# A change to a kernel

A Trainium2 kernel in raw Bass. Each change is traced through the code before it is run; then its result is given, and at the end why.

## The inputs

From the reference program:

~~~python
D_MODEL = 1024
BATCH = 1
SEQ = 256
DEPTH = 1
RWKV_HEADS = 8
RWKV_HEAD_DIM = 64
RWKV_WIDTH = RWKV_HEADS * RWKV_HEAD_DIM
DECAY_LORA = 64
ICLR_LORA = 64
GN_EPS = 64e-5
ATT_HEADS = 8
ATT_HEAD_DIM = 64
ATT_WIDTH = ATT_HEADS * ATT_HEAD_DIM
KV_LATENT = 128
IDX_HEADS = 8
IDX_HEAD_DIM = 64
TOPK_MAX = 256
Q_BLOCK = 128
NUM_BUCKETS = 32
MAX_DISTANCE = 128
NORM_EPS = 1e-6
COL_SIZES = (RWKV_WIDTH, RWKV_WIDTH, RWKV_WIDTH, DECAY_LORA, ICLR_LORA, RWKV_WIDTH,
             ATT_WIDTH, KV_LATENT, ATT_WIDTH, IDX_HEADS * IDX_HEAD_DIM, IDX_HEAD_DIM, IDX_HEADS,
             D_MODEL, D_MODEL)
N_SHIFT = 3 * RWKV_WIDTH + DECAY_LORA + ICLR_LORA
N_IN = sum(COL_SIZES)
CHUNK = 64
HG_HEADS = 8
HG_DK = 128
HG_DV = D_MODEL // HG_HEADS
HG_KW = HG_HEADS * HG_DK
HG_VW = HG_HEADS * HG_DV
FOX_HEADS = 8
FOX_DH = 128
FOX_W = FOX_HEADS * FOX_DH
MEM_LEN = 256
MEM_HEADS = 4
MEM_DH = D_MODEL // MEM_HEADS
D_FF = 2816
N_BRANCH = 2
EPS = 1e-6
IN_COLS = sum(IN_SPLITS)
def setup_inputs(seed=0):
    out = dict(first_inputs(seed))
    for name, value in second_inputs(seed + 1).items():
        if name != "x":
            out[name + "_2"] = value
    return out
def setup_inputs(seed=0):
    import zlib
    import numpy as np
    out = dict(_drawn_inputs(seed))
    spreads = {}
    factors = {'ada_b': 3.415,
     'norm_g': 3.047,
     'w2': 6.171,
     'k_k': 37.719,
     'k_a': 4.816,
     'lnx_g': 21.274,
     'lnx_b': 46.533,
     'kv_norm_g': 8.0,
     'rel_bias': 4.063,
     'b_gate_2': 8.0,
     'ffn2_pre_g_2': 3.097,
     'ffn2_post_g_2': 4.234}
    for name, (base, spread) in spreads.items():
        noise = np.random.default_rng([zlib.crc32(name.encode()), seed]).standard_normal(out[name].shape)
        drawn = base * np.exp(spread * noise) if base else spread * noise
        out[name] = __import__('jax').numpy.asarray(drawn.astype(out[name].dtype))
    for name, factor in factors.items():
        out[name] = (out[name] * factor).astype(out[name].dtype)
    return out
~~~

## The kernel

This version passes the check below. Parts that the changes do not touch are left out, as marked.

~~~python
import math
from contextlib import ExitStack
import numpy as np
import concourse.bass as bass
from concourse import mybir
F32 = mybir.dt.float32
F32R = mybir.dt.float32r
U32 = mybir.dt.uint32
ALU = mybir.AluOpType
ACT = mybir.ActivationFunctionType
AX = mybir.AxisListType
P = 128
NRAW, NHL = 4, 3
# ... lines 14 to 57 left out
class Engine:
# ... lines 59 to 61 left out
    def __call__(self, fn, *waits, inc=True, cost=0.1):
        if self.serial and self.n:
            waits += (self.last(),)
        self.wait(*waits)
# ... lines 66 to 71 left out
    def wait(self, *waits):
        for w in waits:
            for sem, v in (w if isinstance(w, list) else [w]):
                if v > self.seen.get(sem.name, 0):
                    self.seen[sem.name] = v
                    self.ops.append((None, (sem, v)))
                    self.t = max(self.t, self.when.get((sem.name, v), 0.0))
    def last(self):
        return (self.sem, self.n)
# ... lines 81 to 90 left out
class Loader:
    def __init__(self):
        self.q, self.count = Engine(None, False), {}
    def __call__(self, out, in_, sem, *waits):
        self.q.wait(*waits)
        self.q.ops.append((lambda e: e.dma_start(out, in_), (sem, 16)))
        self.count[sem.name] = self.count.get(sem.name, 0) + 16
# ... lines 98 to 100 left out
def program(nc, I, consts, vecs, out):
    Engine.when.clear()
    ctx = ExitStack()
    with ctx:
# ... lines 105 to 114 left out
        V, A, G, T = (Engine(sem(n), s) for n, s in
                      [("s_vec", True), ("s_act", True), ("s_pool", True), ("s_pe", False)])
        load = Loader()
# ... lines 118 to 121 left out
        s_misc = sem("s_misc")
        s_out = sem("s_out")
        NC = CON["hot"][0]
        con = glob("con", [P, NC])
# ... lines 126 to 131 left out
        row = glob("row", [P, 1024])
        st = glob("st", [P, 16])
        PS = [ctx.enter_context(nc.psum_tensor(f"ps{i}", [P, 512], F32)) for i in range(8)]
        free = [[] for _ in range(8)]
# ... lines 136 to 150 left out
        def enter():
            f = fence()
            for e in (V, A, G):
                e.wait(f)
# ... lines 155 to 158 left out
        def tt(E, o, a, b, op, *w):
            return E(lambda e: e.tensor_tensor(o, a, b, op), *w, cost=elementwise(E, o))
        def ts(E, o, a, s1, s2, op0, op1, *w):
            if op1 is None:
                return E(lambda e: e.tensor_scalar(o, a, s1, None, op0), *w, cost=elementwise(E, o))
            return E(lambda e: e.tensor_scalar(o, a, s1, s2, op0, op1), *w, cost=elementwise(E, o))
        def stt(o, a, s, b, op0, op1, *w):
            return V(lambda e: e.scalar_tensor_tensor(out=o, in0=a, scalar=s, in1=b, op0=op0, op1=op1), *w,
                     cost=elementwise(V, o))
        def act(o, a, f, *w, **kw):
            return A(lambda e: e.activation(o, a, f, **kw), *w, cost=elementwise(A, o))
        def recip(o, a, *w):
            return V(lambda e: e.reciprocal(o, a), *w, cost=0.1 + 0.0064 * width(o))
        def cp(E, o, a, *w):
            if E is A:
                return act(o, a, ACT.Copy, *w)
            return E(lambda e: e.tensor_copy(o, a), *w, cost=elementwise(E, o))
# ... lines 176 to 187 left out
        def split_tiles(dst, src, *w):
            for f in range(src.shape[1]):
                hi, lo = (q[:, f, :] for q in dst.p)
# ... lines 191 to 195 left out
        WAIT = "wait"
# ... lines 197 to 236 left out
        def do(fn):
            tasks.append(fn)
# ... lines 239 to 242 left out
        def tmslabs(w, cols, fn, half=None, skew=False):
# ... lines 244 to 259 left out
        def prefetch():
            while ring["fetched"] < len(slabs):
                i = ring["fetched"]
                parts, shape, _ = slabs[i]
# ... lines 264 to 268 left out
                dst = view(raw[i % NRAW], shape)
# ... lines 270 to 273 left out
        def split_ahead(upto):
            while ring["split"] < min(upto, len(slabs)):
                i = ring["split"]
                if not slabs[i][2]:
# ... lines 278 to 284 left out
                    hi_tok[i] = cp(A, h[:, 0:n], r[:, 0:n], dma_tok[i], *[use_tok[j] for j in before])
                    lo_tok[i] = tt(G, l[:, 0:n], r[:, 0:n], h[:, 0:n], ALU.subtract, hi_tok[i])
                    prefetch()
                ring["split"] += 1
        def take(E=None):
# ... lines 290 to 293 left out
            if slabs[i][2]:
                E.wait(dma_tok[i])
                return view(raw[i % NRAW], slabs[i][1])
            T.wait(hi_tok[i], lo_tok[i])
            c = place[i] % NHL
            return view(whi[c], slabs[i][1]), view(wlo[c], slabs[i][1])
        def give(E=T, n=1):
            for i in range(ring["taken"] - n, ring["taken"]):
                use_tok[i] = E.last()
        def run_tasks():
            prefetch()
            for t in tasks:
                for _ in t() or ():
                    advance()
        def rms_rows(src, n, col, junk, *w, eps=0):
# ... lines 309 to 311 left out
            a = act(r, r, ACT.Sqrt, scale=1.0 / n, bias=C("eps", eps, 1))
            return recip(r, r, a)
        class Ready:
            def __init__(self, hi, lo):
                self.p, self.tok = (hi, lo), [[] for _ in range(hi.shape[1])]
        h_ = Ready(*hT)
        def norm(xn, tmp, src, g, *w, dst=h_, bias=None, scale=None, scaled=True):
            scale = scale or (lambda f: vcol(g, f))
            def rstd(t, junk):
                r = st[:, t:t + 1]
                act(junk, src[:, t, :], ACT.Square, w[t], accum_out=r)
                a = act(r, r, ACT.Sqrt, scale=1.0 / 1024, bias=C("eps", 0, 1))
                return recip(r, r, a)
            v = list(w)
            if scaled:
                for t in range(2):
                    q = rstd(t, xn[:, t, :])
                    a = act(xn[:, t, 512:1024], src[:, t, 512:1024], ACT.Copy, q, scale=st[:, t:t + 1])
                    q = ts(V, xn[:, t, 0:512], src[:, t, 0:512], st[:, t:t + 1], None, ALU.mult, None)
                    v[t] = [q, a]
                    yield
                src_ = xn
            else:
                src_ = src
            bs = [bank("side") for _ in range(4)]
            for t in range(2):
                for f in range(8):
                    b = bs[f // 2]
                    o = (f % 2) * 256 + t * 128
                    k = tr(PS[b][:, o:o + 128], src_[:, t, f * 128:f * 128 + 128], free[b], v[t], inc=True)
            for f0 in range(0, 8, 2):
                b = bs[f0 // 2]
                if bias is None:
                    for f in (f0, f0 + 1):
                        a = act(dst.p[0][:, f, :], PS[b][:, (f - f0) * 256:(f - f0) * 256 + 256], ACT.Copy, k, scale=scale(f))
                for f in (f0, f0 + 1):
                    i = PS[b][:, (f - f0) * 256:(f - f0) * 256 + 256]
                    hi, lo = dst.p[0][:, f, :], dst.p[1][:, f, :]
                    if bias is None:
# ... lines 351 to 358 stand in the diff
                yield
            if not scaled:
                for t in range(2):
                    rstd(t, xn[:, t, :])
        def run(gen):
            for _ in gen:
                pass
        row_free = [[]]
        x_tok = [None, None]
        def load_row(name, c0=0):
            a = I[name]
            if len(a.shape) == 2:
                a = a.rearrange("a n -> (a n)")
# ... lines 372 to 391 stand in the diff
        def tm_out(key, lhs, khs, evac, kind="main", nk=8):
            if khs[0] == 0:
                tm_banks[key] = [bank(kind), bank(kind)]
            bs = tm_banks[key]
            w = []
            for t in range(2):
                for i, kh in enumerate(khs):
                    if t == 0:
                        w.append(take())
                    hi, lo = w[i]
                    for k in range(2):
                        kk = 2 * kh + k
                        l = [z[:, kk, t * 128:t * 128 + 128] for z in lhs.p]
                        m = mm3(PS[bs[t]][:, :], l, (hi[:, k, :], lo[:, k, :]), kk == 0, kk == nk - 1,
                                *(free[bs[t]] if kk == 0 else []), lhs.tok[kk], inc=(k == 1))
# ... lines 407 to 416 left out
        def fm_tiles(n, rhs, evac, nk=8, kind="main", hold=False):
            per = 8 // nk
            for j0 in range(0, n, 2):
                b = bank(kind)
                w = min(2, n - j0)
                for j in range(j0, j0 + w):
                    if j % per == 0:
                        held[0] = take()
                    hi, lo = held[0]
                    c0 = (j % per) * 128
                    for k in range(nk):
                        m = mm3(PS[b][:, (j - j0) * 256:(j - j0) * 256 + 256], (hi[:, k, c0:c0 + 128], lo[:, k, c0:c0 + 128]),
# ... lines 429 to 438 left out
        def attention(bufs, heads, logits, mask, vt, nkt, outp):
            z, pt, red = bufs
            pt_free = []
            for g in range(0, len(heads), 4):
                for t in range(2):
                    n = 128 * nkt[t]
                    for h0 in range(0, 4, 2):
                        b = bank("side")
                        T.wait(free[b])
# ... lines 448 to 451 left out
                        if m is None:
                            v = cp(V, z[t][:, h0:h0 + 2, :], i, k, pt_free)
                        else:
                            v = tt(V, z[t][:, h0:h0 + 2, :], i, m.unsqueeze(1).broadcast_to([P, 2, n]), ALU.add, k, pt_free)
# ... lines 456 to 460 left out
                    for h in range(4):
                        a = act(zt[:, h, :], zt[:, h, :], ACT.Exp, v, bias=red[:, t, 0, h:h + 1],
# ... lines 463 to 466 left out
                    for h0 in range(0, 4, 4 // nkt[t]):
# ... lines 468 to 473 left out
                        o = pt[:, h0:h0 + nh, 0:nkt[t], t * 128:t * 128 + 128]
                        i = PS[b][:, :].rearrange("p (j k q) -> p j k q", j=nh, k=nkt[t])
                        c = cp(V, o, i, m, pt_free)
                        free[b] = [c]
                    yield
                for j in range(4):
                    h = heads[g + j]
                    b = bank("side")
                    if nkt[0] == 2:
                        mm(PS[b][:, 0:256], vt(h, 0), pt[:, j, 0, :], True, False, c, free[b])
                        m = mm(PS[b][:, 0:256], vt(h, 1), pt[:, j, 1, :], False, True, inc=True)
                    else:
                        mm(PS[b][:, 0:256], vt(h, 0), pt[:, j, 0, :], True, False, c, free[b])
                        m = mm(PS[b][:, 128:256], vt(h, 1), pt[:, j, 1, 128:256], False, True, inc=True)
                    free[b] = [outp(h, PS[b][:, 0:256], m)]
                    yield
                pt_free = [m]
        t_vec = load(vec[:, :], vecs, s_vecs)
        for e in (V, A):
            e.wait(t_vec)
        first = {}
# ... lines 495 to 502 stand in the diff
        qq = B1("qq", [P, 8, 256])
        qT, qiT = qq[:, 0:4, :], qq[:, 4:8, :]
        kiT = B1("kiT", [P, 256])
        lat = B1("lat", [P, 2, 128])
        latT = B1("latT", [P, 256])
# ... lines 508 to 514 left out
        DSA = {}
        for n, sh in [("qabs", [P, 8, 256]), ("hk0", [P, 8, 128]), ("hk1", [P, 8, 256]), ("sc0", [P, 128]),
                      ("sc1", [P, 256]), ("wk0", [P, 128]), ("wk1", [P, 256]), ("rl", [P, 2, 2, 256]),
                      ("top", [P, 8]), ("olT", [P, 2, 256]), ("z0", [P, 4, 128]), ("red", [P, 2, 3, 4])]:
            DSA[n] = B1(n, sh)
        small = {}
        def load_small():
            load(w2a2[0:64, :], I["w2"].rearrange("a r n -> (a r) n"), s_misc)
            load(w2a2[64:128, :], I["a2"].rearrange("a r n -> (a r) n"), s_misc)
            load(wukT[:, :, :], I["w_uk"], s_misc)
            load(wuv[:, :], I["w_uv"].rearrange("a c h d -> (a c) (h d)"), s_misc)
            load(kvg[:, :], I["kv_norm_g"].broadcast_to([P, 128]), s_misc)
            load(hot[:, :], consts[0:32, NC:NC + 384], s_misc)
            small["t"] = load(relb[:, :], I["rel_bias"], s_misc)
        def distance_bias():
            b = bank("side")
# ... lines 531 to 545 stand in the diff
        hot = M1("hot", [32, 384])
        biasv = row[0:8, 512:896]
        hsc = M1("hsc", [P, 8])
        S = M1
        a = act(cs[:, :], vcol("c", 0, 8), ACT.Sigmoid)
# ... lines 551 to 561 stand in the diff
                for k in range(4):
                    kk = 4 * kh + k
                    if pe:
                        for f in range(2):
                            m = mm(PS[2 + f][:, j:j + 1], w[:, k, f * 128:f * 128 + 128], cs[:, kk:kk + 1], kk == 0, kk == 7,
                                   cs_tok, inc=True)
                    elif kk == 0:
                        v = ts(V, o, w[:, 0, :], cs[:, 0:1], None, ALU.mult, None, acc_free[z])
                    else:
                        v = stt(o, w[:, k, :], cs[:, kk:kk + 1], o, ALU.mult, ALU.add)
                give(T if pe else V)
# ... lines 573 to 579 stand in the diff
            if j == 7:
                mv, bv = (q.rearrange("p (j f) -> p j f", f=2) for q in (mod[:, 0:16], vcol("ada_b", 0, 16)))
                for f in range(2):
                    free[2 + f] = [tt(V, mv[:, :, f], PS[2 + f][:, 0:8], bv[:, :, f], ALU.add, m)]
                stt(hsc[:, :], mod[:, 8:16], 1.0, vcol("norm_g", 0, 8), ALU.add, ALU.mult)
        def ada_slabs(j):
            for kh in range(2):
                slab([(None, ada[512 * kh:512 * kh + 512, 256 * j:256 * j + 256].rearrange("(k p) n -> p k n", p=P))], (4, 256), True)
            tasks.append((lambda: ada_cols(j)) if j < 8 else lambda: gate_rows(j))
        def gate_rows(j):
            b = bank("main")
            for kh in range(2):
                w = take(T)
                for k in range(4):
                    kk = 4 * kh + k
# ... lines 595 to 598 left out
                give(T)
            o = row[:, 256 * j - 2048:256 * j - 1792]
            free[b] = [tt(V, o, PS[b][:, 0:256], o, ALU.add, m, row_tok[0])]
            row_free[0] = free[b]
            yield
        for j in range(8):
# ... lines 605 to 614 stand in the diff
                do(lambda: next(first["n"]))
        do(lambda: (ada_sum(5), ada_sum(7)))
        def first_norm():
            run(first["n"])
            distance_bias()
        do(first_norm)
        w_in = I["w_in"].rearrange("a r n -> (a r) n")
        RW = [None]
        SC = [None]
        R = {}
        def open_rwkv():
# ... lines 626 to 642 left out
        do(open_rwkv)
        def shifted(t0):
            def evac(j0, p, m):
# ... lines 646 to 648 left out
                a = cp(A, u, p, m, R.get(("u", z), []))
                tt(V, d[:, :, 1:256], u[:, :, 0:255], u[:, :, 1:256], ALU.subtract, a)
                v = ts(V, d[:, :, 0:1], u[:, :, 0:1], -1.0, None, ALU.mult, None)
                for j in range(n):
                    f = t0 + j0 + j
                    v = stt(R["rkv"][:, f, :], d[:, j, :], vcol("shift_mu", f), u[:, j, :], ALU.mult, ALU.add)
                R["u", z] = [v]
                R["tok"] = v
                return a
            return evac
# ... lines 659 to 664 stand in the diff
            r, k, v_, wa = R["rkv"][:, 0:4, :], R["rkv"][:, 4:8, :], R["rkv"][:, 8:12, :], R["rkv"][:, 12, :]
            AR, bt, kt, c, lw, a, kkn = (R[n] for n in ("AR", "bt", "kt", "c", "lw", "a", "kkn"))
            sq = kt
            t = act(wa[0:64, :], wa[0:64, :], ACT.Tanh, R["tok"])
            for dst, p0, cb in ((lw, 0, "w0"), (a, 64, "a0")):
                for f in range(0, 4, 2):
# ... lines 671 to 674 left out
                    for j in range(2):
                        q = act(dst[:, f + j, :], PS[b][:, j * 256:j * 256 + 256], ACT.Sigmoid, m, bias=vcol(cb, f + j))
                    free[b] = [q]
                yield
            for f in range(4):
                s = act(sq[:, f, :], k[:, f, :], ACT.Square, scale=vcol("k_k", f))
            for f in range(4):
                ts(V, kkn[:, f, :], k[:, f, :], vcol("k_k", f), None, ALU.mult, None)
# ... lines 683 to 688 left out
            ts(V, lw[:, :, :], lw[:, :, :], -math.exp(-0.5), None, ALU.mult, None, q)
            for f in range(4):
                V(lambda e, f=f: e.tensor_tensor_scan(c[:, f, :], C("reset"), lw[:, f, :], 0.0, ALU.mult, ALU.add), cost=0.35)
            yield
            for f in range(4):
                ts(V, bt[:, f, :], bt[:, f, :], 1e-12, None, ALU.max, None, n)
# ... lines 695 to 697 left out
            for f in range(4):
                ts(V, bt[:, f, :], a[:, f, :], -1.0, vcol("k_a", f), ALU.add, ALU.mult)
            stt(k, bt[:, :, :], 1.0, k, ALU.add, ALU.mult)
            yield
            cv = c[:, :, :].rearrange("p f (c t) -> p (f c) t", c=2)
            cp(V, R["mid"][:, :], cv[:, :, 63])
# ... lines 704 to 706 left out
            v = tt(V, R["esc"][:, :], c[:, :, 127], mid[:, :, 1], ALU.add)
# ... lines 708 to 712 left out
            a2 = act(kt[:, :, :], c[:, :, :], ACT.Exp, scale=-1.0)
            tt(V, bt[:, :, :], kkn[:, :, :], a[:, :, :], ALU.mult)
            stt(ARv[:, :, 0, :], ARv[:, :, 0, :], -1.0, kkn[:, :, :].rearrange("p f (c t) -> p (f c) t", c=2),
# ... lines 716 to 719 left out
            while not R.get("r and v"):
                yield WAIT
            sq = kkn
            for f in range(4):
                v = stt(sq[:, f, :], r[:, f, :], vcol("r_k", f), k[:, f, :], ALU.mult, ALU.mult, R["tok"])
# ... lines 725 to 740 left out
            for e in (V, A, G):
                e.wait(m2, V.last(), A.last(), G.last())
# ... lines 743 to 753 left out
        def rwkv_heads(z):
# ... lines 755 to 772 left out
            def half(buf, n, l, c):
# ... lines 774 to 778 left out
            for f in (z, z + 2):
# ... lines 780 to 804 left out
                for l in range(1, 7):
# ... lines 806 to 808 left out
                    x_tok = cp(A, halves(X1, l, 0), all_out(b, l), m, z_tok)
# ... lines 810 to 908 left out
        def sig_fm(dst, t0, bias=None):
# ... lines 910 to 916 left out
        def ki_cols():
# ... lines 918 to 921 left out
            hi, lo = held[0]
# ... lines 923 to 929 left out
        def ckv_cols():
            hi, lo = take()
# ... lines 932 to 941 left out
        def dsa():
            A.wait(DSA["t_hk"])
# ... lines 944 to 955 left out
            for h in (0, 1, 4, 5):
# ... lines 957 to 961 left out
                qa_tok = act(qabs[:, h:h + 3:2, :], PS[b][:, :].rearrange("p (j t) -> p j t", j=2), ACT.Copy, m, scale=0.125)
# ... lines 963 to 965 left out
            for t in range(2):
                n = 128 * (t + 1)
                for h in (0, 1, 4, 5):
# ... lines 969 to 977 left out
                    for j in range(2):
                        if h + j == 0:
                            v = ts(V, sc[t][:, :], r[:, 0, :], wi[:, t, 0:1], None, ALU.mult, None, a)
                        else:
                            v = stt(sc[t][:, :], r[:, j, :], wi[:, t, h + 2 * j:h + 2 * j + 1], sc[t][:, :], ALU.mult, ALU.add, a)
# ... lines 983 to 985 left out
                tt(V, s[:, n - 128:n], s[:, n - 128:n], C("causal"), ALU.add)
# ... lines 987 to 992 left out
                ts(V, w[:, :], w[:, :], -2.0e38, NEG, ALU.is_ge, ALU.mult)
                tt(V, w[:, n - 128:n], w[:, n - 128:n], C("causal"), ALU.add)
            while not R.get("za zb"):
                yield WAIT
            def logits(h, t, o):
                n = 128 * (t + 1)
                mm(o, qabs[:, h, t * 128:t * 128 + 128], latT[:, 0:n], True, False, lat_tok, qa_tok, DSA["t_hk"])
                return mm(o, C("flip"), hk[t][:, h, :], False, True, inc=True)
            ol_free = [[], []]
            def outp(h, p, m):
                a = cp(A, olT[:, h % 2, :], p, m, ol_free[h % 2])
# ... lines 1004 to 1010 left out
            yield from attention(([DSA["z0"], rl[:, :, :, :].rearrange("p a b k -> p (a b) k")],
                                  qq[:, :, :].rearrange("p (j k) t -> p j k t", k=2), DSA["red"]),
# ... lines 1013 to 1018 left out
        gtm = gab[:, :, :].rearrange("p f t -> p (f t)").rearrange("p (t n) -> p t n", t=2)
        def gate_cols(n):
            def evac(t, p, m):
                return act(gtm[:, t, 512 * n:512 * n + 512], p, ACT.Sigmoid, m)
            tmslabs(w_in, [(3912 + 512 * n, 512)], lambda kh: tm_out(f"g{n}", h_, kh, evac))
        beside(*g_r, g_rw)
# ... lines 1025 to 1030 stand in the diff
        fmslab(w_in, 3776, 128, lambda: None)
        fmslab(w_in, 3840, 128, ki_cols)
        do(lambda: R.update({"dsa in": V.last()}))
        beside(*g_r, g_rw, g_ds)
        for j in range(2):
            col(1664 + 256 * j, lambda j=j: fm_tiles(2, h_, silu_fm(za, 2 * j)))
        for j in range(2):
            col(2816 + 256 * j, lambda j=j: fm_tiles(2, h_, silu_fm(zb, 2 * j)))
        do(lambda: R.update({"za zb": True}))
        do(lambda: (row_free[0].append(DSA["t_hk"]), load_row("ada_b", 2048)))
# ... lines 1041 to 1045 left out
        def finish_a():
            v = V.last()
            SC[0].close()
            RW[0].close()
            for e in (A, G):
                e.wait(v)
# ... lines 1052 to 1055 left out
            R["final_g"] = load(za[:, :, :].rearrange("p f t -> p (f t)"),
                                I["final_g"].rearrange("(a n) -> a n", a=1).broadcast_to([P, 1024]), s_misc,
                                V.last(), A.last(), G.last())
            first["x"] = load(x[:, :, :], I["x"].rearrange("a (t p) d -> p (a t) d", p=P), s_const, R["ya"])
        do(finish_a)
        beside(g_ds)
        def branch(tag, w, lhs, evac, half=None, skew=False):
            wv = w.rearrange("a r n -> (a r) n")
            nk = wv.shape[0] // 128
            for n in range(2):
                tmslabs(wv, [(512 * n, 512)],
                        lambda kh, n=n: tm_out(f"{tag}{n}", lhs(), kh, lambda t, p, m: evac(n, t, p, m), nk=nk),
                        half if n == 0 else None, skew and n == 1)
# ... lines 1069 to 1073 left out
        def second_branch(g, ready):
            def evac(n, t, p, m):
                o = g()[:, t, 1024 + 512 * n:1536 + 512 * n]
                k = tt(V, o, o, p, ALU.mult, m)
                ready[n, t] = tt(V, o, o, g()[:, t, 512 * n:512 * n + 512], ALU.add)
                return k
            return evac
        def to_h(g, ready, me):
            g = g()
            for n in range(2):
                for t in range(2):
# ... lines 1085 to 1092 left out
                    hi, lo = (q[:, 4 * n:4 * n + 4, t * 128:t * 128 + 128] for q in hT)
                    a = cp(A, hi, p, m)
                    free[b] = [tt(V, lo, p, hi, ALU.subtract, a)]
                    for f in range(4 * n, 4 * n + 4):
                        h_.tok[f] = (h_.tok[f] if t else []) + [a, V.last()]
# ... lines 1098 to 1101 left out
        def finish_b():
            split_tiles(YA["b"], zb[:, :, :], V.last())
            early_sqrt()
        do(finish_b)
# ... lines 1106 to 1109 left out
        do(lambda: advance_past(g_t, 2))
        def wo_evac(n, t, p, m):
            gate = row[:, 512 * n:512 * n + 512]
            y = gtm[:, t, 512 * n:512 * n + 512]
            k = tt(V, y, p, gate, ALU.mult, m)
            row_free[0] = [k]
            o = x[:, t, 512 * n:512 * n + 512]
            x_tok[t] = tt(V, o, o, y, ALU.add, first["x"])
            return k
        branch("wo", I["w_o"], lambda: h_, wo_evac, half=g_t, skew=True)
        def after_block1():
            for t in range(2):
                v = x_tok[t]
                r = st[:, t:t + 1]
                act(gab[:, 4 * t:4 * t + 4, :].rearrange("p f t -> p (f t)"), x[:, t, :], ACT.Square, v, accum_out=r)
                a = act(r, r, ACT.Sqrt, scale=1.0 / 1024, bias=C("eps", 0, 1))
                recip(r, r, a)
                x_tok[t] = stt(x[:, t, :], x[:, t, :], r, za[:, :, :].rearrange("p f t -> p (f t)"), ALU.mult, ALU.mult,
# ... lines 1128 to 1131 left out
        do(after_block1)
        def ffn(tag, w_in_, w_down, pre, post_row):
            wv = w_in_.rearrange("a r n -> (a r) n")
            wd = w_down.rearrange("a r n -> (a r) n")
            L = {}
            def start():
                S = L["S"] = Scope()
# ... lines 1139 to 1145 stand in the diff
                run(norm(L["yg"], None, x, pre, *x_tok, scaled=False))
                L["r"] = V.last()
            do(start)
            def turn_over():
                if L["pend"] is None:
                    return
                u, v = L["pend"]
                z = u % 2
                b = bank("side")
                for j in range(2):
                    for t in range(2):
                        m = tr(PS[b][:, j * 256 + t * 128:j * 256 + t * 128 + 128], L["ac"][:, z, t, j * 128:j * 128 + 128],
                               v, free[b], inc=True)
                L["acfree"] = [m]
                p = PS[b][:, :].rearrange("p (j t) -> p j t", j=2)
                hi, lo = (q[:, 2 * u:2 * u + 2, :] for q in L["aT"])
                a = cp(A, hi, p, m)
                free[b] = [tt(V, lo, p, hi, ALU.subtract, a)]
                L["pend"] = None
            for u in range(11):
                def evac(t, p, m, u=u):
                    r = st[:, t:t + 1]
                    a = act(L["sg"][:, t, :], p[:, 0:256], ACT.Silu, m, L["r"], scale=r)
                    v = stt(L["ac"][:, u % 2, t, :], p[:, 256:512], r, L["sg"][:, t, :], ALU.mult, ALU.mult, a,
                            L.get("acfree", []))
                    if t == 1:
                        L["pend2"] = (u, v)
                    return v
                def unit(khs, u=u, ev=evac):
                    run(tm_out(f"f{tag}{u}", h_, khs, ev))
                    kh = khs[0]
                    if kh == 1:
                        turn_over()
                    elif kh == 3:
                        L["pend"] = L["pend2"]
                tmslabs(wv, [(256 * u, 256), (2816 + 256 * u, 256)], unit)
            def down(kk):
                if kk == 0:
                    turn_over()
                    L["bk"] = [bank(k) for k in ("main", "main", "main", "side")]
                    T.wait([V.last(), A.last()])
# ... lines 1187 to 1189 left out
                for t in range(2):
                    for n in range(2):
                        b = L["bk"][2 * t + n]
                        for i, q in enumerate(kks):
                            if t + n == 0:
                                w.append(take())
                            hi, lo = w[i]
                            m = mm3(PS[b][:, :], [z[:, q, t * 128:t * 128 + 128] for z in L["aT"]],
# ... lines 1198 to 1204 stand in the diff
            for kk in range(22):
                slab([(None, wd[128 * kk:128 * kk + 128, :].rearrange("(k p) n -> p k n", p=P))], (1, 1024))
                if True:
                    tasks.append(lambda kk=kk: down(kk))
            def end():
                L["S"].close()
                enter()
            do(end)
        ffn("1", I["ffn1_w_in_2"], I["ffn1_w_down_2"], "ffn1_pre_g_2", "ffn1_post_g_2")
        w2 = I["w_in_2"].rearrange("a r n -> (a r) n")
        Z = {}
        def mix_start():
            S = Z["S"] = Scope()
            for n in ("qb", "kb"):
                Z[n] = S(n, [P, 8, 256])
            Z["vb"] = S("vb", [P, 2, 1024])
            Z["ga"] = S("ga", [P, 8, 256])
            Z["lf"] = S("lf", [8, 4, 256])
            Z["sel"] = S("sel", [8, 8, 128])
            Z["lb"] = S("lb", [P, 2, 8])
            Z["gt"] = S("gt", [P, 16, 256])
            Z["fox"] = ([S("z0f", [P, 4, 128]), S("z1f", [P, 4, 256])], S("ptf", [P, 4, 2, 256]), S("redf", [P, 2, 3, 4]))
# ... lines 1227 to 1231 left out
            run(norm(Z["i"], None, x, "mix_pre_g_2", *x_tok))
# ... lines 1233 to 1235 left out
            ts(V, lb[:, 1, :], lb[:, 0, :], -1.0, 1.0, ALU.mult, ALU.add, a)
            cp(V, Z["sel"][:, :, :], con[0:8, CON["ident"][0]:CON["ident"][0] + 8].unsqueeze(2).broadcast_to([8, 8, 128]))
        do(mix_start)
        def f_evac(t0):
            def evac(j0, p, m):
                a = act(Z["k"][:, t0:t0 + 2, :], p, ACT.Sigmoid, m)
                for j in range(2):
                    f = t0 + j
                    v = ts(V, Z["E"][:, f, :], Z["k"][:, f, :], Z["lb"][:, 1, f:f + 1], Z["lb"][:, 0, f:f + 1],
                           ALU.mult, ALU.add, a)
                ts(V, Z["k"][:, t0:t0 + 2, :], Z["E"][:, t0:t0 + 2, :], -1.0, 1.0, ALU.mult, ALU.add)
                return a
            return evac
        for j in range(4):
            fmslab(w2, 1024 + 256 * j, 256, lambda j=j: fm_tiles(2, h_, f_evac(2 * j)))
        for j in range(4):
            fmslab(w2, 256 * j, 256, lambda j=j: fm_tiles(2, h_, (lambda t0: lambda j0, p, m: silu_fm(Z["q"], t0)(j0, p, m))(2 * j)))
        def tm_copy(key, dst):
            for n in range(2):
                def evac(t, p, m, n=n):
                    return cp(V, dst()[:, t, n * 512:n * 512 + 512], p, m)
                yield n, evac
        def hgrn():
# ... lines 1259 to 1262 left out
            a = act(E[:, :, :], E[:, :, :], ACT.Ln, V.last())
            for f in range(8):
                v = V(lambda e, f=f: e.tensor_tensor_scan(b_[:, f, :], C("reset"), E[:, f, :], 0.0, ALU.mult, ALU.add), a, cost=0.35)
            zt = G(lambda e: e.memset(AD[:, :, :, :], 0.0))
            yield
            def masked(l, lhs, rhs, tok, part=range(8)):
                B = 64 if l is None else 1 << l
                mask = (ident if l is None else C("off", 128 * l, 128)).bitcast(U32)
                def odd(ap):
                    if l is None:
# ... lines 1273 to 1298 left out
            for l in range(8):
                B = 1 << l
                for g in range(2):
                    f0 = 4 * g
# ... lines 1303 to 1372 left out
        def scaled(key, t0, s):
# ... lines 1374 to 1378 left out
            fmslab(w2, 5120 + 256 * j, 256, lambda j=j: fm_tiles(2, h_, copy_fm(Z["kb"], 2 * j)))
        for n, ev in tm_copy("v", lambda: Z["vb"]):
            tmslabs(w2, [(6144 + 512 * n, 512)], lambda kh, n=n, ev=ev: tm_out(f"v{n}", h_, kh, ev))
        def fb_cols():
            def evac(j0, p, m):
# ... lines 1384 to 1388 left out
                a = act(t1, t1, ACT.Ln, bias=C("one", 0, 1, rows=8))
                stt(xx, xx, 0.0, t1, ALU.min, ALU.subtract, a)
                V(lambda e: e.tensor_tensor_scan(nc_, C("one", rows=8), xx, 0.0, ALU.mult, ALU.add))
                ts(V, lf[:, 3, :], nc_, -1.0, None, ALU.mult, None)
                return k
            return fm_tiles(1, h_, evac)
        fmslab(w2, 7168, 128, fb_cols)
        def fox():
            def logits(h, t, o):
                n = 128 * (t + 1)
                mm(o, Z["qb"][:, h, t * 128:t * 128 + 128], Z["kb"][:, h, 0:n], True, False, Z["fox in"])
                return mm(o, Z["sel"][:, h, :], Z["lf"][:, 3, 0:n], False, True, inc=True)
            def mask(t):
                return C("causal") if t == 0 else con[:, CON["zero"][0]:CON["zero"][0] + 256]
            def outp(h, p, m):
                return cp(V, Z["qb"][:, h, :], p, m)
# ... lines 1405 to 1407 left out
        def tm_view(key, f0=0):
            return Z[key][:, f0:f0 + 8, :].rearrange("p f t -> p (f t)").rearrange("p (t n) -> p t n", t=2)
        def gate2(n):
            def evac(t, p, m):
                o = tm_gt()[:, t, 512 * n:512 * n + 512]
                v = tt(V, o, p, row[:, 512 * (n % 2):512 * (n % 2) + 512], ALU.add, m, row_tok[0])
                row_free[0] = [v]
                act(o, o, ACT.Sigmoid, v)
                return v
            tmslabs(w2, [(7176 + 512 * n, 512)], lambda kh: tm_out(f"gt{n}", h_, kh, evac))
        def tm_gt():
            return Z["gt"][:, :, :].rearrange("p f t -> p (f t)").rearrange("p (t n) -> p t n", t=2)
        do(lambda: Z.update({"fox in": [V.last(), A.last()]}))
# ... lines 1421 to 1423 left out
        do(lambda: load_row("b_gate_2", 1024))
        def tm_silu(key, dst):
            for n in range(2):
                def evac(t, p, m, n=n):
                    o = dst()[:, t, n * 512:n * 512 + 512]
# ... lines 1429 to 1431 left out
        for n, ev in tm_silu("ga", lambda: tm_view("ga")):
            tmslabs(w2, [(3072 + 512 * n, 512)], lambda kh, n=n, ev=ev: tm_out(f"ga{n}", h_, kh, ev))
        do(lambda: Z.update({"ga done": [V.last()]}))
        for n in (2, 3):
            gate2(n)
        do(lambda: load_row("mix_post_g_2"))
        finish(g_h)
        def end_hgrn():
# ... lines 1440 to 1442 left out
            Z["oa"] = Ready(F("oahi", [P, 8, 256], F32R), F("oalo", [P, 8, 256], F32R))
            split_tiles(Z["oa"], Z["ga"], Z["ga tok"])
        do(end_hgrn)
        beside(g_f)
        branch("ba", I["w_branch_a_2"], lambda: Z["oa"], first_branch(tm_gt))
        finish(g_f)
        def split_b():
            split_tiles(Z["oa"], Z["qb"], V.last(), T.last())
            Z["mem"] = load(tm_view("kb"), I["mem_2"].rearrange("a (t p) d -> p (a t) d", p=P), s_misc, fence())
        do(split_b)
        ready_2 = {}
        g_t2 = chain(lambda: to_h(tm_gt, ready_2, lambda: g_t2))
        beside(g_t2)
# ... lines 1456 to 1465 stand in the diff
        wmo = I["w_mo_2"].rearrange("a r n -> (a r) n")
        def mem_norm():
            early_sqrt()
            yield
# ... lines 1470 to 1476 stand in the diff
                x_tok[t] = post(tm_view("gt"), t, False)
            yield
            load_row("mem_post_g_2")
            yield from norm(tm_view("gt"), None, x, "mem_pre_g_2", *x_tok)
        g_e = chain(mix_end)
        beside(g_e)
        for j in range(4):
            fmslab(wkv, 256 * j, 256, lambda j=j: fm_tiles(2, Z["oa"], copy_fm(Z["kb"], 2 * j)))
        finish(g_e)
        for j in range(4):
            fmslab(wmq, 256 * j, 256, lambda j=j: fm_tiles(2, h_, scaled("qb", 2 * j, 1.0 / 16)))
        def mem_attention():
            z = [Z["gt"][:, 4 * t:4 * t + 4, :] for t in range(2)]
            pt = Z["gt"][:, 8:16, :].rearrange("p (j k) t -> p j k t", k=2)
            red = Z["fox"][2]
            t0 = [V.last(), A.last()]
            for t in range(2):
                for h0 in (0, 2):
                    b = bank("side")
                    for j in range(2):
                        h = h0 + j
                        for d in range(2):
                            m = mm(PS[b][:, j * 256:j * 256 + 256], Z["qb"][:, 2 * h + d, t * 128:t * 128 + 128],
                                   Z["kb"][:, 2 * h + d, :], d == 0, d == 1, t0, free[b], inc=(d == 1))
                    free[b] = [cp(V, z[t][:, h0:h0 + 2, :], PS[b][:, :].rearrange("p (j k) -> p j k", j=2), m)]
                yield
            for t in range(2):
# ... lines 1504 to 1506 left out
                for h in range(4):
                    a = act(zt[:, h, :], zt[:, h, :], ACT.Exp, v, bias=red[:, t, 0, h:h + 1], accum_out=red[:, t, 1, h:h + 1])
# ... lines 1509 to 1511 left out
                for h0 in (0, 2):
# ... lines 1513 to 1517 left out
                    c = cp(V, pt[:, h0:h0 + 2, :, t * 128:t * 128 + 128],
                           PS[b][:, :].rearrange("p (j k q) -> p j k q", j=2, k=2), m)
                    free[b] = [c]
            yield
            while not Z.get("v done"):
                yield WAIT
            for f in range(0, 8, 2):
                b = bank("side")
                for j in range(2):
                    for k in range(2):
                        m = mm(PS[b][:, j * 256:j * 256 + 256], Z["vb"][:, k, (f + j) * 128:(f + j) * 128 + 128],
                               pt[:, (f + j) // 2, k, :], k == 0, k == 1, c, V.last(), free[b], inc=(k == 1))
                i = PS[b][:, :].rearrange("p (j t) -> p j t", j=2)
                hi, lo = (q[:, f:f + 2, :] for q in Z["oa"].p)
                a = cp(A, hi, i, m)
                q = tt(V, lo, i, hi, ALU.subtract, a)
                Z["oa"].tok[f] = Z["oa"].tok[f + 1] = [a, q]
                free[b] = [q]
            early_sqrt()
        g_a = chain(mem_attention)
        beside(g_a)
        for n, ev in tm_copy("mv", lambda: Z["vb"]):
# ... lines 1540 to 1546 stand in the diff
            Z["F"].close()
            Z["S"].close()
            enter()
        do(mem_end)
        ffn("2", I["ffn2_w_in_2"], I["ffn2_w_down_2"], "ffn2_pre_g_2", "ffn2_post_g_2")
        bias_dram = nc.dram_tensor("bias_scratch", (8, 384), F32, kind="Internal").ap()
        run_tasks()
        t_out = load(out.rearrange("a (t p) d -> p (a t) d", p=P), x[:, :, :], s_out, V.last())
        load.q.wait(t_out, (s_misc, load.count[s_misc.name]))
        block = ctx.enter_context(nc.Block())
        @block.sync
        def _(e):
            load.q.play(e)
        @block.vector
        def _(e):
            V.play(e)
        @block.scalar
        def _(e):
            A.play(e)
        @block.gpsimd
        def _(e):
            G.play(e)
        @block.tensor
        def _(e):
            T.play(e)
# ... lines 1572 to 1575 left out
def kernel(**inputs):
# ... lines 1577 to 1585 left out
    for name, (o, w) in VEC.items():
# ... lines 1587 to 1589 left out
        elif name == "shift_mu" or a.size == 128 * w:
            vecs[:, o:o + w] = a.reshape(w, 128).T
# ... lines 1592 to 1600 left out
~~~

## The check

Each version is built for the chip and then run in the instruction-level simulator with its race detector on. The run must end, and the outputs must be finite and agree with the reference within bounds. A version can fail by a data race, a semaphore race, a deadlock, NaN or inf, wrong values, a read of memory that it has not written, or a refusal by the build. The simulator fills memory that was never written with NaN and refuses most reads of bytes that still belong to an earlier tile.

## Change 1, to the kernel above

~~~diff
--- before.py
+++ after.py
@@ -351,8 +351,8 @@
                         q = stt(lo, i, scale(f), hi, ALU.mult, ALU.subtract, a)
                     else:
                         o = tmp[:, f - f0, :]
-                        q = ts(V, o, i, scale(f), bias(f), ALU.mult, ALU.add, k)
-                        a = cp(A, hi, o, q)
+                        a = act(hi, i, ACT.Identity, k, scale=scale(f), bias=bias(f))
+                        ts(V, o, i, scale(f), bias(f), ALU.mult, ALU.add, k, a)
                         q = tt(V, lo, o, hi, ALU.subtract, a)
                     dst.tok[f] = [a, q]
                 free[b] = [q]
@@ -372,20 +372,19 @@
             row_tok[0] = load(row[:, :], a[c0:c0 + 1024].rearrange("(a n) -> a n", a=1).broadcast_to([P, 1024]), s_row,
                               *row_free[0])
         row_tok = [None]
-        def post_evac(y, yg, t, n, p, m):
+        def post_evac(yg, t, n, p, m):
             c = slice(n * 512, n * 512 + 512)
-            v = cp(V, y[:, t, c], p, m)
-            tt(G, yg[:, t, c], y[:, t, c], row[:, c], ALU.mult, row_tok[0], v)
+            v = tt(V, yg[:, t, c], p, row[:, c], ALU.mult, m, row_tok[0])
+            row_free[0] = [v]
             return act(p, p, ACT.Square, v, accum_out=st[:, 8 + 2 * t + n:9 + 2 * t + n])
         def post(yg, t, half):
-            a, g = A.last(), G.last()
+            a = A.last()
             r = st[:, 12 + t:13 + t]
             v = tt(V, r, st[:, 8 + 2 * t:9 + 2 * t], st[:, 9 + 2 * t:10 + 2 * t], ALU.add, a)
             q = 4.0 if half else 1.0
             a = act(r, r, ACT.Sqrt, v, scale=q / 1024, bias=C("eps", 2 if half else 0, 1))
             recip(r, r, a)
-            row_free[0] = [g]
-            return stt(x[:, t, :], yg[:, t, :], r, x[:, t, :], ALU.mult, ALU.add, g)
+            return stt(x[:, t, :], yg[:, t, :], r, x[:, t, :], ALU.mult, ALU.add)
         def early_sqrt():
             act(st[:, 15:16], C("eps", 0, 1), ACT.Sqrt)
         tm_banks = {}
@@ -495,8 +494,6 @@
         def load_first():
             first["x"] = load(x[:, :, :], I["x"].rearrange("a (t p) d -> p (a t) d", p=P), s_const)
             first["con"] = load(con[:, :], consts[:, 0:NC], s_const)
-            for e in (V, A, G, T):
-                e.wait(first["con"])
         B1 = Scope()
         za = B1("za", [P, 4, 256])
         zb = B1("zb", [P, 4, 256])
@@ -531,15 +528,18 @@
             m = mm(PS[b][0:8, 0:384], relb[:, :], hot[:, :], True, True, small["t"], free[b], inc=True)
             q = cp(V, biasv, PS[b][0:8, 0:384], m)
             free[b] = [q]
-            t_b = load(bias_dram, biasv, s_misc, q)
+            DSA["t_bias"] = q
+        def store_bias():
+            DSA["t_b"] = load(bias_dram, biasv, s_misc, DSA["t_bias"])
+        def load_bias():
             for t in range(2):
                 n = 128 * (t + 1)
                 DSA["t_hk"] = load(DSA[f"hk{t}"][:, :, :], bass.AP(bias_dram.tensor, 128 * (1 - t), [[1, 128], [384, 8], [1, n]]),
-                                   s_misc, t_b)
+                                   s_misc, DSA["t_b"])
         M1 = Scope()
         cs = B1("cs", [P, 8])
         ones1 = B1("ones1", [P, 1])
-        acc = row[:, 0:512].rearrange("p (z n) -> p z n", z=2)
+        acc = row[:, :].rearrange("p (z n) -> p z n", z=4)
         mod = M1("mod", [P, 16])
         xn0 = M1("xn0", [P, 2, 1024])
         tmp0 = M1("tmp0", [P, 2, 256])
@@ -551,11 +551,12 @@
         V(lambda e: e.memset(ones1[:, :], 1.0))
         v = tt(V, cs[:, :], cs[:, :], vcol("c", 0, 8), ALU.mult, a)
         cs_tok = v
-        acc_free, acc_tok = [[], []], {}
+        acc_free, acc_tok = [[], [], [], []], {}
+        V_COLS = [1, 2, 4, 5, 7]
         ada = I["ada_w"].rearrange("a r n -> (a r) n")
         def ada_cols(j):
-            pe = j % 2 == 0
-            z = (j // 2) % 2
+            pe = j % 3 == 0
+            z = V_COLS.index(j) % 4 if not pe else 0
             o = acc[:, z, :]
             for kh in range(2):
                 w = take(T if pe else V)
@@ -573,7 +574,7 @@
             if not pe:
                 acc_tok[j] = v
         def ada_sum(j):
-            z = (j // 2) % 2
+            z = V_COLS.index(j) % 4
             for f in range(2):
                 m = mm(PS[2 + f][:, j:j + 1], acc[:, z, f * 128:f * 128 + 128], ones1[:, :], True, True, acc_tok[j], inc=True)
             acc_free[z] = row_free[0] = [m]
@@ -605,10 +606,11 @@
             ada_slabs(j)
             if j == 1:
                 do(load_first)
-            if j in (4, 6):
-                do(lambda j=j: ada_sum(j - 3))
+            for i in {3: [1], 5: [2], 6: [4]}.get(j, []):
+                do(lambda i=i: ada_sum(i))
             if j == 4:
                 do(load_small)
+                do(lambda: [e.wait(first["con"]) for e in (V, A, G, T)])
                 do(lambda: first.update(n=norm(xn0, tmp0, x, "norm_g", first["x"], first["x"], bias=lambda f: mod[:, f:f + 1],
                                                scale=lambda f: hsc[:, f:f + 1])))
             if j in (4, 6):
@@ -659,6 +661,7 @@
         def rkv_cols(j):
             fmslab(w_in, 256 * j, 256, lambda: fm_tiles(2, h_, shifted(2 * j)))
         rkv_cols(2)
+        do(store_bias)
         rkv_cols(3)
         fmslab(w_in, 1536, 128, lambda: fm_tiles(1, h_, shifted(12)))
         def rwkv():
@@ -1025,6 +1028,7 @@
         for j in (4, 5, 0, 1):
             rkv_cols(j)
         do(lambda: R.update({"r and v": True}))
+        do(load_bias)
         col(2688, ckv_cols, 128)
         for j in range(4):
             col([2176, 2432, 3328, 3584][j], lambda j=j: fm_tiles(2, h_, copy_fm(qq, 2 * j)))
@@ -1139,7 +1143,6 @@
                 L["aT"] = [S("aThi" + tag, [P, 22, 256], F32R), S("aTlo" + tag, [P, 22, 256], F32R)]
                 L["sg"] = S("sg" + tag, [P, 2, 256])
                 L["ac"] = S("ac" + tag, [P, 2, 2, 256])
-                L["y"] = S("y" + tag, [P, 2, 1024])
                 L["yg"] = S("yg" + tag, [P, 2, 1024])
                 L["pend"] = None
                 load_row(post_row)
@@ -1198,7 +1201,7 @@
                                     (hi[:, 0, n * 512:n * 512 + 512], lo[:, 0, n * 512:n * 512 + 512]), q == 0, q == 21,
                                     free[b] if q == 0 else [], inc=(q == 21 or t + n == 2))
                         if kk == 21:
-                            free[b] = [post_evac(L["y"], L["yg"], t, n, PS[b][:, :], m)]
+                            free[b] = [post_evac(L["yg"], t, n, PS[b][:, :], m)]
                     if kk == 21:
                         x_tok[t] = post(L["yg"], t, True)
                 give(n=len(kks))
@@ -1456,10 +1459,10 @@
         branch("bb", I["w_branch_b_2"], lambda: Z["oa"], second_branch(tm_gt, ready_2))
         do(lambda: advance_past(g_t2, 2))
         wout = I["w_out_2"].rearrange("a r n -> (a r) n")
-        def post_slabs(w, key, lhs, y, yg, half=None):
+        def post_slabs(w, key, lhs, yg, half=None):
             for n in range(2):
                 tmslabs(w, [(512 * n, 512)], lambda kh, n=n: tm_out(
-                    f"{key}{n}", lhs(), kh, lambda t, p, m: post_evac(tm_view(y), tm_view(yg), t, n, p, m)), half if n == 0 else None,
+                    f"{key}{n}", lhs(), kh, lambda t, p, m: post_evac(tm_view(yg), t, n, p, m)), half if n == 0 else None,
                     n == 1)
         wkv = I["w_mkv_2"].rearrange("a r n -> (a r) n")
         wmq = I["w_mq_2"].rearrange("a r n -> (a r) n")
@@ -1470,7 +1473,7 @@
             yield from norm(tm_view("qb"), None, tm_view("kb"), "mem_kv_g_2", Z["mem"], Z["mem"], dst=Z["oa"])
         g_m = chain(mem_norm)
         beside(g_t2, g_m)
-        post_slabs(wout, "wout", lambda: h_, "ga", "gt", half=g_t2)
+        post_slabs(wout, "wout", lambda: h_, "gt", half=g_t2)
         finish(g_m)
         def mix_end():
             for t in range(2):
@@ -1540,7 +1543,7 @@
             tmslabs(wkv, [(1024 + 512 * n, 512)], lambda kh, n=n, ev=ev: tm_out(f"mv{n}", Z["oa"], kh, ev))
         do(lambda: Z.update({"v done": True}))
         finish(g_a)
-        post_slabs(wmo, "wmo", lambda: Z["oa"], "qb", "kb")
+        post_slabs(wmo, "wmo", lambda: Z["oa"], "kb")
         def mem_end():
             for t in range(2):
                 x_tok[t] = post(tm_view("kb"), t, False)
~~~

### Trace

1. The diff, in order.
 - `norm`, biased branch: ScalarE now forms `hi` straight from PSUM with `scale=scale(f), bias=bias(f)`; the V `ts` follows it.
 - `post_evac`/`post`: the GpSimd multiply and buffer `y` go; V multiplies PSUM by `row` into `yg`; `row_free` is set per evacuation.
 - `load_first`: the four engine waits on `first["con"]` go; they reappear as a task at j == 4.
 - `distance_bias`: split into the PE/V part, `store_bias` and `load_bias`, on `s_misc`.
 - `acc`: four slots of 256 columns over all of `row`; PE takes j = 0, 3, 6 and V takes 1, 2, 4, 5, 7; the sums are rescheduled.
 - `L["y"]` is removed; `post_slabs` loses its `y` argument.

2. Accumulator slots. `V_COLS.index(j) % 4` gives 1→0, 2→1, 4→2, 5→3, 7→0. Only slot 0 is reused. Sum 1 is issued in the task after column 3 and sets `acc_free[0]`; column 7's first `ts` waits on it. Sum 2 follows column 5, sum 4 follows column 6, and sums 5 and 7 come last. Every V column is summed once; columns 0, 3 and 6 come from PE. All eight columns of `PS[2]` and `PS[3]` are filled.

3. Does a sum's start flag break a PE column's accumulation? The Trainium skill's PSUM page says `first_mm` clears bits over the bank, not data. Column 3's chain runs kk 0 to 7 before the sum task, and column 6's likewise, so no chain is open when a sum starts. Closed.

4. `biasv = row[0:8, 512:896]` now overlaps slots 2 and 3. It is written by `cp(V, biasv, ..., m)`, where `m` is a PE matmul issued after sums 4, 5 and 7. The TensorE page says matmuls complete in program order, so those reads are finished. Before `load_row("ada_b", 2048)` overwrites `row`, `row_free[0].append(DSA["t_hk"])` adds a wait. Closed.

5. The `s_misc` counts, on the printed lines: `load_small` makes seven loads, so `small["t"]` is 112. The store waits on V's `q`, which follows the matmul that waited for 112, and it ends at 128. Both bias loads wait for 128 and end at 144 and 160; `t_hk` is 160, with both needed. No partial count can meet these waits. `load_bias` runs before `beside(*g_r, g_rw, g_ds)`, so `dsa` finds `t_hk` set.

6. The moved wait on `con`. `s_const` gets 16 from `x` and 32 after `con`. A bare wait for 16 could be met by a mixture of the two loads. The new task at j == 4 makes all four engines wait for 32 before `first["n"]` is advanced, so `Engine.wait` drops the later 16 through `seen`. Between j == 1 and that task, the printed column code and `ada_sum(1)` read `cs`, `ones1`, `acc` and weights, not `con`. The lambda returns a four-item list, which only calls `advance()` four times. Closed.

7. `post_evac`: V's `tt` has one PSUM operand and one SBUF operand, which is legal. It waits for `m` and `row_tok[0]`; `Square` then waits on `v`, and its token frees the bank. In `post`, the first `tt` waits for `A.last()`, and the final `stt` reads `yg` written by serial V. The G token is no longer needed. For `wmo`, `yg` is `kb`, whose PE reads in the attention precede `m` on the PE queue; for `wout`, the transposes of `gt` that feed `h_` precede the matmuls using them. Closed.

8. Now the first hunk. The new line is `a = act(hi, i, ACT.Identity, k, scale=scale(f), bias=bias(f))`. For the first norm, `scale=lambda f: hsc[:, f:f + 1]` and `bias=lambda f: mod[:, f:f + 1]`. Who writes those? V does, under j == 7 in the sum: two `tt` into `mv`, then `stt(hsc[:, :], mod[:, 8:16], 1.0, ...)`. The old first reader was V's own `ts`, behind V's serial wait, and ScalarE's copy waited on `q`. The new reader is ScalarE, a different engine.

9. Does `k` carry that ordering? Issue order on the first trip: `next(first["n"])` at j == 4 does t = 0, and at j == 6 does t = 1, giving `v[t] = [q, a]`. Only afterwards comes `(ada_sum(5), ada_sum(7))`, with the two `tt` and the `stt` on V. Then `run(first["n"])` issues sixteen transposes waiting on `free[b]` and `v[t]`. The V tokens `q` in `v` are older than the `stt`.

10. Could `free[b]` close it? `free[2 + f]` holds the tokens of the two `tt`. Which banks `bank("side")` returns is left out. If banks 2 and 3 are among the four, the transposes order `mod` before `k`. The `hsc` `stt` is issued after both `tt` and its token is stored nowhere, so no choice of bank covers it.

11. Could ScalarE have waited on V otherwise? Its serial wait covers only its own previous instruction. In the scaled loop it waited on `q`, older than the `stt`. A weight split waits on `dma_tok` and `use_tok`; the ada slabs' `use_tok` was taken from `V.last()` inside `ada_cols`, at latest column 7, before the sum. `run(first["n"])` comes straight after the sums, with no `enter()` or fence between. For f = 0 the `act` is the first instruction after `k`, and the V `ts` that would follow `hsc` comes behind it and waits for `a`, the opposite direction.

12. Is there a deadlock from V waiting on `a`? `a` depends on `k` and A's past only, so no.

13. Weighing. Slots, `s_misc`, `con` and the post path close. The uncovered access is ScalarE's first read of `hsc[:, 0:1]` against V's `stt` write: no semaphore path joins them, whatever the engines' speed. In practice the sixteen transposes may give V time, so the values may be right, but the race detector judges ordering. A data race is forecast in the first norm.

Verdict before the run: it fails with a data race (chance of passing: 8 in 100).

### Result

The version failed with a data race.

~~~text
RaceCondition: Single-core race (core 0)
READ(hsc) without proper synchronization with prior op WRITE(hsc) which is DVE instruction #49, but this READ is only synchronized with DVE instructions through #48.
Prior Instruction I-1310 : DVE TensorScalarPtr wait:S[s_vec]>=48 out=[dt.float32@hsc_set:[[8, 128], [1, 8]]] in=[dt.float32@mod_set+8:[[16, 128], [1, 8]], 1, dt.float32@vec_set+8:[[162, 128], [1, 8]]] op0=AluOpType.add reverse0=False op1=AluOpType.mult reverse1=False apply_transpose=False is_tensor_scalar_addr=False is_scalar_tensor_tensor=True is_tensor_tensor_scan=False negate_second_output=False  update:S[s_vec]++1
Current Instruction I-3435 : ACT Activation wait:S[s_act]>=9 out=[dt.float32r@hThi_set:[[2048, 128], [1, 256]]] in=[dt.float32@ps3_set:[[512, 128], [1, 256]], dt.float32@mod_set:[[16, 128], [1, 1]], dt.float32@hsc_set:[[8, 128], [1, 1]], 0] func=ActivationFunctionType.Identity  update:S[s_act]++1
~~~

## Trying a fix

Step 8, with steps 9 to 11, found this: DVE #49 is the `stt` into `hsc`; the `Identity` activation on `ps3` reads `hsc` but is synchronized only through #48. ScalarE must wait for #49 before the resumed norm reads it; one wait in `first_norm` covers every `f`.

~~~diff
--- before.py
+++ after.py
@@ -618,4 +618,5 @@
         do(lambda: (ada_sum(5), ada_sum(7)))
         def first_norm():
+            A.wait(V.last())
             run(first["n"])
             distance_bias()
~~~

`V.last()` is taken after `ada_sum(7)`, so it covers the `stt` and both earlier writes to `mod`. That VectorE work depends on no activation queued behind the new wait, so no cycle arises, and no semaphore count or buffer size changes. The remaining risk is a second fault hidden by the first, in the moved bias loads, the wider `acc`, or the new `post_evac`; the printed orderings there appear sound. Chance of passing: 86 in 100.

The patched version failed with a data race.

~~~text
PsumBankConflict: PSUM bank conflict (core 0): DVE READ(ps3) and the earlier Activation READ(ps3) both use PSUM bank 3, partitions 0-31, and nothing orders them: the earlier instruction is Activation instruction #11 and engine DVE is only synchronized with Activation instructions through #10. Two engines may not access one 2048-byte PSUM bank within the same 32-partition quadrant at the same time, reads included and whether or not their bytes overlap (here partitions 0-127 on Activation and 0-127 on DVE): the bank is one single-ported RAM per partition and the hardware does not arbitrate. On trn2 the NEFF runs to completion and NRT reports TRAINIUM_NC_ERROR_TYPE_PSUM_COLLISION (NRT_EXEC_COMPLETED_WITH_ERR, code 1004), a colliding read can return corrupted data and a colliding Activation or DVE write is mostly dropped; measured for every pairing of a PE write, an Activation read or write and a DVE read or write in one block, clean across quadrants and across banks. Order the two with a semaphore wait, or put them on different banks. (neuron-cc's scheduler fences such pairs, in a pass 
~~~

### A second try, on top of the first

The `hsc` race is gone, so the first cause and patch held; a fault behind it now shows. Activation #11 and a DVE read both use bank `ps3`, with DVE synchronized only through #10. The first message's read waited for `s_act` 9, so it is #10, the `Identity` for f = 0. The V `ts` for f = 0 waits for #10. ScalarE then issues #11, the `Identity` for f = 1, whose half lies in the same bank; it waits for `k` and ScalarE's past, not for that `ts`. Change 1's first hunk set this off by interleaving two engines' reads. Before V reads a bank, both activations can be done. The unbiased branch already does so: both activations first, then V with the last token. The biased branch takes that form. In `post_evac`, `Square` already waits for `v`.

~~~diff
--- before.py
+++ after.py
@@ -345,4 +345,7 @@
                     for f in (f0, f0 + 1):
                         a = act(dst.p[0][:, f, :], PS[b][:, (f - f0) * 256:(f - f0) * 256 + 256], ACT.Copy, k, scale=scale(f))
+                else:
+                    for f in (f0, f0 + 1):
+                        a = act(dst.p[0][:, f, :], PS[b][:, (f - f0) * 256:(f - f0) * 256 + 256], ACT.Identity, k, scale=scale(f), bias=bias(f))
                 for f in (f0, f0 + 1):
                     i = PS[b][:, (f - f0) * 256:(f - f0) * 256 + 256]
@@ -352,5 +355,4 @@
                     else:
                         o = tmp[:, f - f0, :]
-                        a = act(hi, i, ACT.Identity, k, scale=scale(f), bias=bias(f))
                         ts(V, o, i, scale(f), bias(f), ALU.mult, ALU.add, k, a)
                         q = tt(V, lo, o, hi, ALU.subtract, a)
~~~

Each `ts` now waits for the second activation of its bank, and later activations go to another bank, so the two engines never read one bank unordered. `free[b]` still holds the last subtract, which follows every read. Instruction counts and buffers stay the same, and no activation waits for a V instruction behind it, so no cycle arises. A further hidden fault after the first norm remains possible, but the printed orderings close. Chance of passing: 85 in 100.

The patched version passed the check.

The pass confirms that the wait in `first_norm` and the paired activations together satisfy the check; the patched version was not run on a chip. The patch cures both faults. The second try's statement that later activations go to another bank rests on `bank`, which is left out. It keeps ScalarE's direct formation of `hi` and gives up the unsafe overlap of the second activation with the first `ts` in a bank. The wait could also stand on the first `Identity` activation alone, taking the token of the `hsc` write.

## Why change 1 failed

Two rules decide the case. The Trainium skill's architecture page says that engines synchronize only through semaphores and calls unsynced access a real hazard, so a chip could read stale scales. Before the change `hsc` was read first by V's own `ts`, behind V's serial wait, and ScalarE's copy waited for that `ts`.

The second rule is for PSUM. The skill's PSUM page says that two different engines may not access one bank in the same 32-partition quadrant at once, reads included and disjoint columns included. A chip does not arbitrate: it reports an error, and colliding reads mostly return wrong data. Before the change ScalarE's copy read `tmp` in SBUF through `o`. In the biased branch V alone read the bank after the transposes, so there was no second engine to order.

The trace in hindsight. The forecast of a data race in the first norm was right. Steps 8 to 11 decided it. Steps 8 to 10 hold, and so does the conclusion of step 11, but one detail of step 11 is false: `give(T if pe else V)` takes `use_tok` from `T.last()` for columns 0, 3 and 6, not from `V.last()`. Those tokens also come before the `stt`. Step 10 left the choice of banks open, since `bank` is left out; `ps3` in the message shows that bank 3 was used, and synchronization through #48 fits a token stored in `free[3]`.

The trace missed the second fault in the same hunk. Step 12 looked at the new wait of V on `a` only for a deadlock, and step 13 named one uncovered access. Neither asked what ScalarE does in the bank for f = 1 while V's `ts` for f = 0 reads it. The first try's forecast looked for a hidden fault in other hunks, and the second run found it in this one. Step 7's account of `wout` leans on left-out lines of `to_h`.

To carry over. When an operation moves to another engine, trace every operand, per-partition scale and bias included, to its last writer, and check that a chain of waits orders the new engine after that writer's own token or, where the writer is a compute instruction, a later token of the same engine on a compute instruction or a drain, not only after the one just before it. If the moved operation accesses PSUM, check also that no other engine can access the same bank in the same 32-partition quadrant meanwhile, in the next turn of the loop as well.
